# Start-up loads and norm statistics reordered, and the readiness table for the first block's interleaved projections re-timed

A Trainium2 kernel in Tile, reviewed for correctness before it was run.

## The reference

~~~python
import jax, jax.numpy as jnp
from jax import lax
import numpy as np
D_MODEL = 2048
BATCH = 1
SEQ = 256
DEPTH = 2
HEAD_DIM = 128
N_HEADS = D_MODEL // HEAD_DIM
BRANCH_WIDTH = N_HEADS * HEAD_DIM
DSWA_PATTERNS = ((128, 1), (512, 4), (2048, 16))
N_GROUPS = 3
DSWA_QBLOCK = 128
MOBA_BLOCK = 256
MOBA_TOPK = 3
MOBA_QCHUNK = 16
N_MIXERS = 2
N_A = (DEPTH + 1) // 2
N_B = DEPTH // 2
A_IN_WIDTH = (3 * N_GROUPS + 1) * BRANCH_WIDTH
B_IN_WIDTH = 4 * BRANCH_WIDTH
EPS = 1e-6
NEG = -1e30
kernel_name = "hybrid_dilated_moba_adaln_trunk"
def rms_norm(x, w):
    xf = x.astype(jnp.float32)
    y = xf * lax.rsqrt(jnp.mean(xf * xf, axis=-1, keepdims=True) + EPS) * w.astype(jnp.float32)
    return y.astype(x.dtype)
def alibi_slopes(n):
    return jnp.exp2(-8.0 * jnp.arange(1, n + 1, dtype=jnp.float32) / n)
def dilated_window_attention(q, k, v, window, dilation, slopes):
    B, S, H, Dh = q.shape
    steps = window // dilation
    QB = DSWA_QBLOCK
    L = S // dilation
    nq = -(-L // QB)
    Lp = nq * QB
    def to_residue(a):
        a = a.reshape(B, L, dilation, H, Dh).transpose(0, 2, 1, 3, 4)
        return jnp.pad(a, ((0, 0), (0, 0), (0, Lp - L), (0, 0), (0, 0)))
    def band(a):
        cur = a.reshape(B, dilation, nq, QB, H, Dh)
        prev = jnp.pad(a, ((0, 0), (0, 0), (QB, 0), (0, 0), (0, 0)))[:, :, :Lp]
        prev = prev.reshape(B, dilation, nq, QB, H, Dh)
        return jnp.concatenate([prev, cur], axis=3)
    qr, kr, vr = to_residue(q), to_residue(k), to_residue(v)
    qb = qr.reshape(B, dilation, nq, QB, H, Dh)
    kw, vw = band(kr), band(vr)
    s = jnp.einsum('brnqhd,brnkhd->brnhqk', qb, kw).astype(jnp.float32) * (Dh ** -0.5)
    qi = jnp.arange(QB)[:, None]
    ki = jnp.arange(2 * QB)[None, :]
    step = qi + QB - ki
    key_l = jnp.arange(nq)[:, None, None] * QB + ki[None] - QB
    ok = ((step >= 0) & (step <= steps))[None] & (key_l >= 0)
    bias = -slopes[:, None, None] * (step * dilation).astype(jnp.float32)
    s = jnp.where(ok[:, None], s + bias, NEG)
    lse = jax.nn.logsumexp(s, axis=-1)
    p = jnp.exp(s - lse[..., None]).astype(v.dtype)
    o = jnp.einsum('brnhqk,brnkhd->brnqhd', p, vw)
    def from_residue(a):
        tail = a.shape[4:]
        a = a.reshape((B, dilation, Lp) + tail)[:, :, :L]
        a = jnp.moveaxis(a, 1, 2)
        return a.reshape((B, S) + tail)
    return from_residue(o), from_residue(jnp.swapaxes(lse, 3, 4))
def dilated_mixer(h, w_in, slopes):
    B, S, _ = h.shape
    parts = jnp.split(h @ w_in, 3 * N_GROUPS + 1, axis=-1)
    heads = lambda a: a.reshape(B, S, N_HEADS, HEAD_DIM)
    outs, lses = [], []
    for g, (window, dilation) in enumerate(DSWA_PATTERNS):
        o, lse = dilated_window_attention(heads(parts[3 * g]), heads(parts[3 * g + 1]),
                                          heads(parts[3 * g + 2]), window, dilation, slopes)
        outs.append(o)
        lses.append(lse)
    alpha = jax.nn.softmax(jnp.stack(lses), axis=0)
    o = jnp.einsum('gbsh,gbshd->bshd', alpha, jnp.stack(outs).astype(jnp.float32))
    return o.reshape(B, S, BRANCH_WIDTH).astype(h.dtype) * jax.nn.silu(parts[-1])
def moba_attention(q, k, v, slopes):
    B, S, H, Dh = q.shape
    BLK = MOBA_BLOCK
    nblk = -(-S // BLK)
    Sp = nblk * BLK
    q, k, v = [jnp.pad(a, ((0, 0), (0, Sp - S), (0, 0), (0, 0))).transpose(0, 2, 1, 3)
               for a in (q, k, v)]
    scale = Dh ** -0.5
    qb = q.reshape(B, H, nblk, BLK, Dh)
    kb = k.reshape(B, H, nblk, BLK, Dh)
    vb = v.reshape(B, H, nblk, BLK, Dh)
    s = jnp.einsum('bhnqd,bhnkd->bhnqk', qb, kb).astype(jnp.float32) * scale
    dist = jnp.arange(BLK)[:, None] - jnp.arange(BLK)[None, :]
    s = jnp.where(dist >= 0, s - slopes[:, None, None, None] * dist.astype(jnp.float32), NEG)
    lse_own = jax.nn.logsumexp(s, axis=-1)
    o_own = jnp.einsum('bhnqk,bhnkd->bhnqd', jnp.exp(s - lse_own[..., None]).astype(v.dtype), vb)
    lse_own = lse_own.reshape(B, H, Sp)
    o_own = o_own.reshape(B, H, Sp, Dh).astype(jnp.float32)
    n_sel = min(MOBA_TOPK, nblk - 1)
    if n_sel == 0:
        o = o_own
    else:
        pos = jnp.arange(Sp)
        qblk = pos // BLK
        kmean = kb.astype(jnp.float32).mean(axis=3).astype(kb.dtype)
        gate = jnp.einsum('bhtd,bhnd->bhtn', q, kmean).astype(jnp.float32)
        past = jnp.arange(nblk)[None, :] < qblk[:, None]
        gate = jnp.where(past, gate, NEG)
        _, idx = lax.top_k(gate, n_sel)
        valid = jnp.arange(n_sel)[None, :] < qblk[:, None]
        QC = MOBA_QCHUNK
        nC = Sp // QC
        q_c = jnp.moveaxis(q.reshape(B, H, nC, QC, Dh), 2, 0)
        i_c = jnp.moveaxis(idx.reshape(B, H, nC, QC, n_sel), 2, 0)
        t_c = pos.reshape(nC, QC)
        v_c = valid.reshape(nC, QC, n_sel)
        bi = jnp.arange(B)[:, None, None, None]
        hi = jnp.arange(H)[None, :, None, None]
        def attend(args):
            qc, ic, tc, vc = args
            kg = kb[bi, hi, ic]
            vg = vb[bi, hi, ic]
            sc = jnp.einsum('bhqd,bhqnkd->bhqnk', qc, kg).astype(jnp.float32) * scale
            kpos = ic[..., None] * BLK + jnp.arange(BLK)
            dd = (tc[:, None, None] - kpos).astype(jnp.float32)
            sc = jnp.where(vc[:, :, None], sc - slopes[:, None, None, None] * dd, NEG)
            sc = sc.reshape(B, H, QC, n_sel * BLK)
            lse = jax.nn.logsumexp(sc, axis=-1)
            p = jnp.exp(sc - lse[..., None]).astype(v.dtype).reshape(B, H, QC, n_sel, BLK)
            return jnp.einsum('bhqnk,bhqnkd->bhqd', p, vg), lse
        o_sel, lse_sel = lax.map(attend, (q_c, i_c, t_c, v_c))
        o_sel = jnp.moveaxis(o_sel, 0, 2).reshape(B, H, Sp, Dh).astype(jnp.float32)
        lse_sel = jnp.moveaxis(lse_sel, 0, 2).reshape(B, H, Sp)
        m = jnp.logaddexp(lse_own, lse_sel)
        o = (jnp.exp(lse_own - m)[..., None] * o_own
             + jnp.exp(lse_sel - m)[..., None] * o_sel)
    return o.transpose(0, 2, 1, 3)[:, :S]
def moba_mixer(h, w_in, slopes):
    B, S, _ = h.shape
    q, k, v, z = jnp.split(h @ w_in, 4, axis=-1)
    heads = lambda a: a.reshape(B, S, N_HEADS, HEAD_DIM)
    o = moba_attention(heads(q), heads(k), heads(v), slopes)
    return o.reshape(B, S, BRANCH_WIDTH).astype(h.dtype) * jax.nn.silu(z)
def setup_inputs(seed: int = 0) -> dict:
    key = jax.random.key(seed)
    ks = jax.random.split(key, 10)
    f32 = jnp.float32
    x = jax.random.normal(ks[0], (BATCH, SEQ, D_MODEL), f32)
    c = jax.random.normal(ks[1], (BATCH, D_MODEL), f32)
    norm_w = 1.0 + 0.02 * jax.random.normal(ks[2], (DEPTH, D_MODEL), f32)
    mod_w = jax.random.normal(ks[3], (DEPTH, D_MODEL, 3 * D_MODEL), f32) * (0.5 * D_MODEL ** -0.5)
    mod_b = 0.02 * jax.random.normal(ks[4], (DEPTH, 3 * D_MODEL), f32)
    a_w_in = jax.random.normal(ks[5], (N_A, D_MODEL, A_IN_WIDTH), f32) * D_MODEL ** -0.5
    a_w_out = jax.random.normal(ks[6], (N_A, BRANCH_WIDTH, D_MODEL), f32) * BRANCH_WIDTH ** -0.5
    b_w_in = jax.random.normal(ks[7], (N_B, D_MODEL, B_IN_WIDTH), f32) * D_MODEL ** -0.5
    b_w_out = jax.random.normal(ks[8], (N_B, BRANCH_WIDTH, D_MODEL), f32) * BRANCH_WIDTH ** -0.5
    final_norm_w = 1.0 + 0.02 * jax.random.normal(ks[9], (D_MODEL,), f32)
    return {"x": x, "c": c, "norm_w": norm_w, "mod_w": mod_w, "mod_b": mod_b,
            "a_w_in": a_w_in, "a_w_out": a_w_out, "b_w_in": b_w_in, "b_w_out": b_w_out,
            "final_norm_w": final_norm_w}
def reference(x, c, norm_w, mod_w, mod_b, a_w_in, a_w_out, b_w_in, b_w_out, final_norm_w):
    slopes = alibi_slopes(N_HEADS)
    cond = jax.nn.silu(c)
    for i in range(DEPTH):
        mod = cond @ mod_w[i] + mod_b[i]
        shift, scale, gate = jnp.split(mod[:, None, :], 3, axis=-1)
        h = rms_norm(x, norm_w[i]) * (1.0 + scale) + shift
        j = i // N_MIXERS
        if i % N_MIXERS == 0:
            y = dilated_mixer(h, a_w_in[j], slopes) @ a_w_out[j]
        else:
            y = moba_mixer(h, b_w_in[j], slopes) @ b_w_out[j]
        x = x + gate * y
    return rms_norm(x, final_norm_w)
_drawn_inputs = setup_inputs
def setup_inputs(seed=0):
    import zlib
    import numpy as np
    out = dict(_drawn_inputs(seed))
    spreads = {}
    factors = {'norm_w': 8.0, 'mod_b': 4.903, 'final_norm_w': 2.791}
    for name, (base, spread) in spreads.items():
        noise = np.random.default_rng([zlib.crc32(name.encode()), seed]).standard_normal(out[name].shape)
        drawn = base * np.exp(spread * noise) if base else spread * noise
        out[name] = __import__('jax').numpy.asarray(drawn.astype(out[name].dtype))
    for name, factor in factors.items():
        out[name] = (out[name] * factor).astype(out[name].dtype)
    return out
~~~

## The kernel before

This version passed the check below.

~~~python
import itertools
import math
from contextlib import ExitStack
import numpy as np
import concourse.bass as bass
import concourse.tile as tile
from concourse import mybir
from concourse.masks import make_identity
from concourse._compat import with_exitstack
F32 = mybir.dt.float32
F32R = mybir.dt.float32r
AF = mybir.ActivationFunctionType
ALU = mybir.AluOpType
AX = mybir.AxisListType
P = 128
S = 256
D = 2048
KC = D // P
H = 16
DH = 128
EPS = 1e-6
SCALE = DH ** -0.5
GC = 512
NB = 4
SLOPES = [2.0 ** (-8.0 * (i + 1) / H) for i in range(H)]
MASKED = -1.0e33
def distance_masks():
    m = np.arange(P)
    def block(tq, tk, rule):
        d = tq[:, None] - tk[None, :]
        return np.where(rule(d), -d.astype(np.float32), np.float32(MASKED)).astype(np.float32)
    near = lambda d: (d >= 0) & (d <= 128)
    every = lambda n: (lambda d: (d >= 0) & (d % n == 0))
    even, odd, low, high = 2 * m, 2 * m + 1, m, m + P
    cols = [block(even, even, near), block(even, odd, near), block(even, even, every(4)), block(even, even, every(16)),
            block(odd, even, near), block(odd, odd, near)]
    cols += [block(q, k, lambda d: d >= 0) for q, k in ((low, low), (high, low), (high, high))]
    return np.ascontiguousarray(np.concatenate(cols, axis=1))
@with_exitstack
def trunk_kernel(ctx: ExitStack, tc: tile.TileContext, x, c, small_w, mod_t, weights, final_norm_w, dmask, out, laid_out):
    nc = tc.nc
    pool = lambda name, bufs, **k: ctx.enter_context(tc.tile_pool(name=name, bufs=bufs, **k))
    const = pool("const", 1)
    hpool = pool("hpool", 1)
    ypool = pool("ypool", 1)
    rawp = pool("rawp", 5)
    wp = pool("wp", NB)
    tp = pool("tp", 3)
    ptp = pool("ptp", 2)
    tmpp = pool("tmpp", 1)
    small = pool("small", 4)
    actp = pool("actp", 1)
    PS = bass.MemoryType.PSUM
    dram = pool("dram", 1, space=bass.MemoryType.DRAM)
    ps_acc = pool("ps_acc", 4, space=PS)
    ps_s = pool("ps_s", 1, space=PS)
    ps_t = pool("ps_t", 1, space=PS)
    ps_o = pool("ps_o", 1, space=PS)
    ps_y = pool("ps_y", 1, space=PS)
    ctx.enter_context(tc.manual_schedule())
    x_v = x[0].rearrange("(m a) d -> m a d", a=2)
    x_h = x[0].rearrange("(a p) d -> p a d", a=2)
    out_h = out[0].rearrange("(a p) d -> p a d", a=2)
    xnT = [ypool.tile([P, 8, S], F32, name=f"xnT{i}", tag=f"y{i}") for i in range(2)]
    xin = [ypool.tile([P, D], F32, name=f"xin{i}", tag=f"y{2 + i}") for i in range(2)]
    c_row = [actp.tile([P, 1024], F32, name=f"c{i}", tag=f"a{8 + i}") for i in range(2)]
    for i in range(2):
        nc.scalar.dma_start(c_row[i][0:1], c[:, i * 1024:(i + 1) * 1024])
    smalls = const.tile([P, 128], F32, name="smalls")
    nc.sync.dma_start(smalls, small_w)
    nwT, mbT = smalls[:, 0:2 * KC], smalls[:, 2 * KC:]
    gate = [const.tile([P, 1024], F32, name=f"gate{i}") for i in range(2)]
    dm = const.tile([P, 9 * P], F32, name="dm")
    ones = const.tile([P, P], F32, name="ones")
    nc.gpsimd.memset(ones, 1.0)
    ident = const.tile([P, P], F32, name="ident")
    make_identity(nc, ident)
    nhalf = const.tile([P, 2], F32, name="nhalf")
    nc.gpsimd.memset(nhalf, -0.5)
    cb = [const.tile([P, 512], F32, name=f"cb{i}") for i in range(4)]
    eps = const.tile([P, 1], F32, name="eps")
    nc.gpsimd.memset(eps, EPS)
    modq = const.tile([P, 96, 4], F32, name="modq")
    modc = const.tile([P, 96], F32, name="modc")
    sc0 = const.tile([P, KC], F32, name="sc0")
    abB = const.tile([P, KC], F32, name="abB")
    ssp = const.tile([P, 8], F32, name="ssp")
    ssb = const.tile([P, 2], F32, name="ssb")
    for i, (p, t) in enumerate(zip((ps_y, ps_t, ps_s, ps_o), "ytso")):
        pcb = p.tile([P, 512], F32, name="pcb", tag=t)
        nc.tensor.matmul(pcb, ones[0:1], c_row[i // 2][0:1, i % 2 * 512:(i % 2 + 1) * 512], start=True, stop=True)
        nc.scalar.activation(cb[i], pcb, AF.Silu)
    warm_ps = ps_acc.tile([P, GC], F32, name="acc", tag="acc")
    def warm(n):
        for _ in range(n):
            nc.tensor.matmul(warm_ps, ones, cb[0], start=True, stop=True, skip_group_check=True)
    slots = {}
    def slot(i, name, dtype=F32):
        if i < 12:
            return actp.tile([P, 1024], dtype, name=name, tag=f"a{i}")
        y = 2 + (i - 12) // 2
        if i % 2 == 0:
            slots[y] = ypool.tile([P, 2048], F32, name=f"ext{y}", tag=f"y{y}")
        return slots[y][:, (i % 2) * 1024:(i % 2 + 1) * 1024]
    early_raw = itertools.cycle((gate[0], gate[1], dm[:, 0:1024]))
    def mod_unit(layer, b, half):
        early = layer == 0 and b < 32 and b % 16 > 0
        raw = next(early_raw) if early else rawp.tile([P, 1024], F32, name="raw", tag="raw")
        nc.sync.dma_start(raw, mod_t[layer, b, half])
        m = 48 * layer + b
        for i in range(2):
            part, q = raw[:, i * 512:(i + 1) * 512], 2 * half + i
            nc.vector.tensor_tensor_reduce(part, part, cb[q], 1.0, 0.0 if q else mbT[:, m:m + 1],
                                           ALU.mult, ALU.add, modq[:, m, q:q + 1])
    def mod_sums(m, n, step=1):
        cols = slice(m, m + (n - 1) * step + 1, step)
        nc.vector.tensor_reduce(modc[:, cols], modq[:, cols], axis=AX.X, op=ALU.add)
    scratch = {}
    def gate_of(n):
        return gate[n // 2][:, n % 2 * 512:(n % 2 + 1) * 512]
    def gate_write(layer):
        scratch[layer] = dram.tile([KC, P], F32, name=f"gate_rows{layer}", tag=f"g{layer}")
        pt = ps_y.tile([P, 512], F32, name="pgt", tag="y")
        nc.tensor.transpose(pt[:KC, :P], modc[:, 48 * layer + 32:48 * layer + 48], ident)
        rows = small.tile([P, P], F32, name="grows", bufs=1)
        nc.scalar.activation(rows[:KC], pt[:KC, :P], AF.Copy)
        nc.gpsimd.dma_start(scratch[layer], rows[:KC])
    def gate_read(layer):
        for i in range(2):
            rows = scratch[layer][8 * i:8 * i + 8].rearrange("(o b) p -> o (b p)", o=1)
            nc.gpsimd.dma_start(gate[i], rows.to_broadcast([P, 1024]))
    def add_pieces(i0, i1, layer, part):
        for n in range(32):
            at(i0 + n * (i1 - i0) // 32, mod_unit, layer, 16 * part + n // 2, n % 2)
        if part == 2:
            at(i1 + 1, mod_sums, 48 * layer + 32, 16)
            at(i1 + 8, gate_write, layer)
            at(i1 + 10, gate_read, layer)
    def scale_b():
        mod_sums(48, 32)
        nc.vector.tensor_tensor(abB, modc[:, 64:80], nwT[:, KC:], op=ALU.mult)
    def rstd_of(ss, n):
        r = small.tile([P, 2], F32, name="rstd")
        nc.vector.tensor_scalar(r[:, :n], ss, 1.0 / D, EPS, op0=ALU.mult, op1=ALU.add)
        nc.gpsimd.tensor_tensor(r[:, :n], r[:, :n], nhalf[:, :n], op=ALU.pow)
        return r
    def split(dst, src):
        hi = dst[:, :, 0]
        nc.scalar.activation(hi, src, AF.Copy)
        nc.vector.tensor_tensor(dst[:, :, 1], src, hi.bitcast(F32), op=ALU.subtract)
    start_r = []
    def start_rstd(tt):
        ss = small.tile([P, 2], F32, name="ss0")
        sq = tmpp.tile([P, 1024], F32, name="sq", tag="tmp")
        st = small.tile([P, 1], F32, name="ss1")
        if tt == 0:
            for i in range(2):
                xi = xin[tt][:, i * 1024:(i + 1) * 1024]
                nc.vector.tensor_tensor_reduce(sq, xi, xi, 1.0, 0.0, ALU.mult, ALU.add, ss[:, i:i + 1])
            nc.vector.tensor_tensor(st, ss[:, 0:1], ss[:, 1:2], op=ALU.add)
            start_r.append(rstd_of(st, 1))
            return
        for i in range(2):
            nc.scalar.activation(sq, xin[tt][:, i * 1024:(i + 1) * 1024], AF.Square, accum_out=ss[:, i:i + 1])
            nc.scalar.activation(st, ss[:, i:i + 1], AF.Identity, scale=1.0 / D, bias=st if i else eps)
        r = small.tile([P, 2], F32, name="rstd")
        nc.gpsimd.tensor_tensor(r[:, 0:1], st, nhalf[:, 0:1], op=ALU.pow)
        start_r.append(r)
    def start_first(tt):
        xc = xin[tt][:, 0:P]
        nc.scalar.activation(xc, xc, AF.Copy, scale=start_r[tt][:, 0:1])
        if tt == 0:
            slots["first"] = ps_s.tile([P, 512], F32, name="pxt", tag="s")
        pt = slots["first"]
        nc.tensor.transpose(pt[:, tt * P:(tt + 1) * P], xc, ident)
        if tt == 1:
            nc.scalar.activation(xnT[0][:, 0], pt[:, 0:S], AF.Copy)
    def start_cols(g):
        return slice(max(4 * g, 1), 4 * g + 4)
    def start_scale(g, tt):
        k = start_cols(g)
        xc = xin[tt][:, k.start * P:k.stop * P]
        nc.gpsimd.tensor_scalar(xc, xc, start_r[tt][:, 0:1], None, op0=ALU.mult)
    def start_transpose(g, tt):
        ks = start_cols(g)
        n = ks.stop - ks.start
        pt = (ps_s, ps_o)[tt].tile([P, 512], F32, name="pxt", tag="so"[tt])
        for b in range(n):
            k = ks.start + b
            nc.tensor.transpose(pt[:, b * P:(b + 1) * P], xin[tt][:, k * P:(k + 1) * P], ident)
        nc.scalar.activation(xnT[g // 2][:, ks.start % 8:ks.start % 8 + n, tt * P:(tt + 1) * P],
                             pt[:, :n * P].rearrange("p (k t) -> p k t", k=n), AF.Copy)
    hA = hpool.tile([P, KC, 2, S], F32R, name="hA", tag="h")
    def rows_ready(k):
        mod_sums(k, 2, 16)
        sc, sh = sc0[:, k:k + 1], modc[:, k:k + 1]
        nc.vector.tensor_tensor(sc, modc[:, 16 + k:17 + k], nwT[:, k:k + 1], op=ALU.mult)
        src = xnT[k // 8][:, k % 8]
        hf = tmpp.tile([P, S], F32, name="hf", tag="tmp")
        if k:
            nc.scalar.activation(hA[:, k, 0], src, AF.Identity, scale=sc, bias=sh)
        else:
            nc.vector.tensor_scalar(hA[:, k, 0], src, sc, sh, op0=ALU.mult, op1=ALU.add)
        nc.scalar.activation(hf, src, AF.Identity, scale=sc, bias=sh)
        if k == 0:
            finish_converts(slice(0, 1))
        nc.vector.tensor_tensor(hA[:, k, 1], hf, hA[:, k, 0].bitcast(F32), op=ALU.subtract)
    def moving(ps, st, kcs, w, tts, first, last, halves=(0, 1)):
        wh, wl = w
        for tt in tts:
            for i, kc in zip(halves, kcs):
                o = ps[tt]
                hi, lo = (st(kc)[:, n, tt * P:(tt + 1) * P] for n in range(2))
                f, l = first and kc == kcs[0], last and kc == kcs[-1]
                nc.tensor.matmul(o, hi, wh[:, i], start=f, stop=False, skip_group_check=True)
                nc.tensor.matmul(o, hi, wl[:, i], start=False, stop=False, skip_group_check=True)
                nc.tensor.matmul(o, lo, wh[:, i], start=False, stop=l, skip_group_check=True)
    def stationary(ps, st, kc, w, i, first, last):
        wh, wl = w
        hi, lo = st(kc)[:, 0, :], st(kc)[:, 1, :]
        for h in range(4):
            o = ps[h // 2][:, h % 2 * S:(h % 2 + 1) * S]
            wc = slice(h * P, (h + 1) * P)
            nc.tensor.matmul(o, wh[:, i, wc], hi, start=first and h % 2 == 0, stop=False, skip_group_check=True)
            nc.tensor.matmul(o, wh[:, i, wc], lo, start=False, stop=False, skip_group_check=True)
            nc.tensor.matmul(o, wl[:, i, wc], hi, start=False, stop=last, skip_group_check=True)
    def stationary_heads(st, us, ws, hs, ps_of, low_first):
        cols = lambda h: slice(h * P, (h + 1) * P)
        parts = [(h, u, i) for h in hs for u in range(len(us)) for i in range(2)]
        def high():
            for h, u, i in parts:
                both = st(2 * us[u] + i).rearrange("p a t -> p (a t)")
                nc.tensor.matmul(ps_of(h), ws[u][0][:, i, cols(h)], both, start=us[u] == 0 and i == 0,
                                 stop=low_first and us[u] == 7 and i == 1, skip_group_check=True)
        def low():
            for h, u, i in parts:
                nc.tensor.matmul(ps_of(h)[:, 0:S], ws[u][1][:, i, cols(h)], st(2 * us[u] + i)[:, 0, :], start=False,
                                 stop=not low_first and us[u] == 7 and i == 1, skip_group_check=True)
        for f in (low, high) if low_first else (high, low):
            f()
    units, steps, tasks, first_tasks, conv = [], [], {}, {}, {}
    def add_unit(w, u, n0, hold=None, after=-1):
        return add_halves([(w, 2 * u, n0), (w, 2 * u + 1, n0)], hold, after)
    def add_halves(halves, hold=None, after=-1):
        laid_out.append(halves)
        units.append({"hold": hold, "after": after, "first": None, "last": None})
        return len(units) - 1
    def add_step(ns, pe):
        i = len(steps)
        steps.append((ns, pe))
        for n in ns if isinstance(ns, tuple) else (ns,):
            if units[n]["first"] is None:
                units[n]["first"] = i
            units[n]["last"] = i
        return i
    def at(i, f, *a):
        tasks.setdefault(i, []).append((f, a))
    def at_once(i, f, *a):
        first_tasks.setdefault(i, []).append((f, a))
    to_finish = []
    def convert(n, halves=False):
        raw = rawp.tile([P, 2, GC], F32, name="raw", tag="raw")
        nc.sync.dma_start(raw, weights[n].rearrange("p (c n) -> p c n", c=2))
        if units[n]["hold"] is None:
            wh = wp.tile([P, 2, GC], F32R, name="wh")
            wl = wp.tile([P, 2, GC], F32R, name="wl")
        else:
            wh, wl = (slot(i, "held", F32R).rearrange("p (c n) -> p c n", c=2) for i in units[n]["hold"])
        for c in [slice(0, 1), slice(1, 2)] if halves else [slice(0, 2)]:
            nc.scalar.activation(wh[:, c], raw[:, c], AF.Copy)
        to_finish.append((raw, wh, wl))
        conv[n] = (wh, wl)
    def finish_converts(c=slice(0, 2)):
        for raw, wh, wl in to_finish:
            nc.vector.tensor_tensor(wl[:, c], raw[:, c], wh[:, c].bitcast(F32), op=ALU.subtract)
        if c.stop == 2:
            to_finish.clear()
    def plan_conversions():
        ring, held, e, plan = [], {}, -1, {}
        for n, u in enumerate(units):
            if u["hold"] is None:
                free = max(u["after"], units[ring[-NB]]["last"] if len(ring) >= NB else -1)
                ring.append(n)
            else:
                free = max(u["after"], held.get(u["hold"][0], -1))
                held[u["hold"][0]] = u["last"]
            e = max(e, free, u["first"] - 8)
            plan.setdefault(e, []).append(n)
        return plan
    groups = {}
    def group_ps(key):
        if key not in groups:
            groups[key] = [ps_acc.tile([P, GC], F32, name="acc", tag="acc") for _ in range(2)]
        return groups[key]
    def head_ps(key, h):
        return groups.setdefault((key, h), None) or groups.update(
            {(key, h): ps_acc.tile([P, GC], F32, name="acc", tag="acc")}) or groups[key, h]
    act = {}
    ys = {}
    def act_of(l, j, p):
        if (l, j, p) not in act:
            act[l, j, p] = slot(slot_of(l, j, p), f"act{l}{j}{p}")
        return act[l, j, p]
    def heads_of(l, j, p):
        return act[l, j, p].rearrange("p (h t) -> p h t", h=4)
    def tokens_of(l, j, p, hh):
        return act[l, j, p].rearrange("p (a n) -> p a n", a=2)[:, :, hh * P:(hh + 1) * P]
    def y_of(l, j):
        if (l, j) not in ys:
            ys[l, j] = ypool.tile([P, 4, 2, S], F32R, name=f"y{l}{j}", tag=f"y{j}")
        return ys[l, j]
    def bias_exp(ps, dmc, slope, parts, t):
        n, w = len(parts), parts[-1].stop
        l, m, nm = (small.tile([P, 2], F32, name=i, bufs=8 if i == "l" else None) for i in ("l", "m", "nm"))
        nc.vector.scalar_tensor_tensor(t[:, :w], dmc, slope / SCALE, ps[:, :w], op0=ALU.mult, op1=ALU.add)
        for i, c in enumerate(parts):
            nc.vector.tensor_reduce(m[:, i:i + 1], t[:, c], axis=AX.X, op=ALU.max)
        nc.vector.tensor_scalar(nm[:, :n], m[:, :n], -SCALE, None, op0=ALU.mult)
        for i, c in enumerate(parts):
            nc.scalar.activation(t[:, c], t[:, c], AF.Exp, bias=nm[:, i:i + 1], scale=SCALE, accum_out=l[:, i:i + 1])
        return l
    def normalize(t, l, parts):
        n = len(parts)
        rl = small.tile([P, 2], F32, name="rl")
        nc.vector.reciprocal(rl[:, :n], l[:, :n])
        for i, c in enumerate(parts):
            nc.vector.tensor_scalar(t[:, c], t[:, c], rl[:, i:i + 1], None, op0=ALU.mult)
    def transpose_p(t, n):
        pt = ps_t.tile([P, 512], F32, name="pst", tag="t")
        for b in range(n):
            nc.tensor.transpose(pt[:, b * P:(b + 1) * P], t[:, b * P:(b + 1) * P], ident)
        pT = ptp.tile([P, 4, P], F32, name="pT")
        nc.scalar.activation(pT[:, :n], pt[:, :n * P].rearrange("p (b q) -> p b q", b=n), AF.Copy)
        return pT
    def item_a(j, hh, tt, base, offsets):
        st = {}
        head = 4 * j + hh
        tok = slice(tt * P, (tt + 1) * P)
        blocks = [(0, slice(0, S)), (1, tok), (2, tok)]
        order = blocks if tt == 0 else blocks[1:] + blocks[:1]
        parts = [slice(0, 512)]
        def s0():
            ps = ps_s.tile([P, 512], F32, name="pss", tag="s")
            n = 0
            for g, ks in order:
                w = ks.stop - ks.start
                nc.tensor.matmul(ps[:, n:n + w], heads_of("A", j, f"q{g}")[:, hh, tok],
                                 heads_of("A", j, f"k{g}")[:, hh, ks], start=True, stop=True)
                n += w
            st["t"] = tp.tile([P, 512], F32, name="t")
            st["l"] = bias_exp(ps, dm[:, 256 * tt:256 * tt + 512], SLOPES[head], parts, st["t"])
        def s1():
            normalize(st["t"], st["l"], parts)
        def s2():
            st["pT"] = transpose_p(st["t"], 4)
        def s3():
            po = ps_o.tile([P, 512], F32, name="po", tag="o")
            vs = []
            for g, ks in order:
                vs += [tokens_of("A", j, f"v{g}", hh)[:, a] for a in ((0, 1) if g == 0 else (tt,))]
            for n, vv in enumerate(vs):
                nc.tensor.matmul(po[:, 0:P], vv, st["pT"][:, n], start=n == 0, stop=n == 3)
            y = small.tile([P, S], F32, name="ysb", bufs=2)
            nc.vector.tensor_tensor(y[:, 0:P], po[:, 0:P], heads_of("A", j, "z")[:, hh, tok], op=ALU.mult)
            split(y_of("A", j)[:, hh:hh + 1, :, tt::2], y[:, None, 0:P])
        for n, f in zip(offsets, (s0, s1, s2, s3)):
            at(base + n, f)
    def item_b(j, hh, base, offsets):
        st = {}
        head = 4 * j + hh
        parts = [slice(0, P), slice(P, 3 * P)]
        def s0():
            ps = ps_s.tile([P, 512], F32, name="pss", tag="s")
            for tt, c in enumerate(parts):
                nc.tensor.matmul(ps[:, c], heads_of("B", j, "q")[:, hh, tt * P:(tt + 1) * P],
                                 heads_of("B", j, "k")[:, hh, :(tt + 1) * P], start=True, stop=True)
            st["t"] = tp.tile([P, 512], F32, name="t")
            st["l"] = bias_exp(ps, dm[:, 768:1152], SLOPES[head], parts, st["t"])
        def s1():
            normalize(st["t"], st["l"], parts)
        def s2():
            st["pT"] = transpose_p(st["t"], 3)
        def s3():
            v = tokens_of("B", j, "v", hh)
            po = ps_o.tile([P, 512], F32, name="po", tag="o")
            for tt in range(2):
                for a in range(tt + 1):
                    nc.tensor.matmul(po[:, tt * P:(tt + 1) * P], v[:, a], st["pT"][:, tt + a],
                                     start=a == 0, stop=a == tt)
            y = small.tile([P, S], F32, name="ysb", bufs=2)
            nc.vector.tensor_tensor(y, po[:, 0:S], heads_of("B", j, "z")[:, hh], op=ALU.mult)
            split(y_of("B", j)[:, hh:hh + 1], y[:, None])
        for n, f in zip(offsets, (s0, s1, s2, s3)):
            at(base + n, f)
    PARTS = ["v0", "v1", "v2", "z", "q0", "k0", "q1", "k1", "q2", "k2"]
    PARTS_B = ["v", "z", "q", "k"]
    COL = {"z": 9}
    for g in range(3):
        COL[f"q{g}"], COL[f"k{g}"], COL[f"v{g}"] = 3 * g, 3 * g + 1, 3 * g + 2
    COL_B = {"q": 0, "k": 1, "v": 2, "z": 3}
    SLOTS_A = [list(range(10)), [10, 11, 12, 13, 14, 15, 0, 1, 2, 3],
               [4, 5, 6, 7, 8, 9, 10, 11, 0, 1], [2, 3, 4, 5, 6, 7, 8, 9, 10, 11]]
    XI = [0, 1, 2, 3]
    HOLD = [(4, 5), (6, 7), (8, 9), (10, 11)]
    EARLY = 6
    def slot_of(l, j, p):
        return SLOTS_A[j][PARTS.index(p)] if l == "A" else 4 + (4 * j + PARTS_B.index(p)) % 8
    wA, wB = "a_w_in", "b_w_in"
    st_a = lambda kc: hA[:, kc]
    def product(p, key, st, n, u, first, last):
        def pe():
            moving(group_ps(key), st, (2 * u, 2 * u + 1), conv[n], (0, 1), first, last)
        return add_step(n, pe)
    def product_half(p, key, n, half, kc, first, last):
        def pe():
            if p[0] != "v":
                stationary(group_ps(key), st_a, kc, conv[n], half, first, last)
            else:
                moving(group_ps(key), st_a, (kc,), conv[n], (0, 1), first, last, (half,))
        return add_step(n, pe)
    def whole_part(l, j, p, st, w, col):
        key = (l, j, p)
        ns = [add_unit(w, u, col) for u in range(8)]
        def pe(us, hs, low_first):
            stationary_heads(st, us, [conv[ns[u]] for u in us], hs, lambda h: head_ps(key, h), low_first)
        def evac_head(h):
            ps = groups[key, h]
            dst = act_of(l, j, p)[:, h * S:(h + 1) * S]
            nc.scalar.activation(dst, ps[:, S:2 * S], AF.Copy)
            nc.vector.tensor_tensor(dst, dst, ps[:, 0:S], op=ALU.add)
            if p[0] == "z" and h == 3:
                nc.scalar.activation(act[l, j, p], act[l, j, p], AF.Silu)
        low_first = False
        for us in ((0, 1), (2,), (3,), (4,), (5,), (6, 7)):
            for hs in [(h,) for h in range(4)] if len(us) == 2 else [range(4)]:
                low_first = us[0] > 0 and not low_first
                i = add_step(tuple(ns[u] for u in us), lambda us=us, hs=hs, low_first=low_first: pe(us, hs, low_first))
                if us[-1] == 7:
                    at_once(i, evac_head, hs[0])
        return i
    def evac_visit(key, j, p, first):
        for n, ps in enumerate(groups[key]):
            dst = act_of("A", j, p)[:, n * GC:(n + 1) * GC]
            if first:
                nc.scalar.activation(dst, ps, AF.Copy)
            else:
                nc.vector.tensor_tensor(dst, dst, ps, op=ALU.add)
    def evac(l, j, p):
        for n, ps in enumerate(groups[l, j, p]):
            dst = act_of(l, j, p)[:, n * GC:(n + 1) * GC]
            nc.scalar.activation(dst, ps, AF.Silu if p[0] == "z" else AF.Copy)
    def silu_in_place(l, j, p):
        nc.scalar.activation(act[l, j, p], act[l, j, p], AF.Silu)
    first_parts = [(0, p) for p in PARTS] + [(1, p) for p in PARTS[:EARLY]]
    READY = [0]
    for n in (9, 9, 10, 11, 11) + (12,) * 10:
        READY.append(READY[-1] + n)
    done = [0] * len(first_parts)
    visits, t = [], 0
    while min(done) < KC:
        n_ready = sum(r <= t for r in READY)
        n = done.index(min(done)) if n_ready < KC else next(i for i, d in enumerate(done) if d < KC)
        k0 = done[n]
        while done[n] < KC and READY[done[n]] <= t:
            done[n] += 1
            t += 1
        visits.append((n, k0, done[n]))
    halves = [(v, n, k) for v, (n, k0, k1) in enumerate(visits) for k in range(k0, k1)]
    columns = lambda n: COL[first_parts[n][1]] * D + first_parts[n][0] * GC
    for i, (v, n, k) in enumerate(halves):
        if i % 2 == 0:
            m = add_halves([(wA, k2, columns(n2)) for _, n2, k2 in halves[i:i + 2]])
        (j, p), (_, k0, k1) = first_parts[n], visits[v]
        product_half(p, ("visit", v), m, i % 2, k, k == k0, k == k1 - 1)
        if k == k1 - 1:
            at_once(i, evac_visit, ("visit", v), j, p, k0 == 0)
            if k == KC - 1 and p == "z":
                at(i + 1, silu_in_place, "A", j, p)
            if (j, p) == (0, PARTS[-1]) and k == KC - 1:
                first_group_end = i
    for k in range(1, KC):
        i0, i1 = READY[k - 1], READY[k]
        for n in range(4):
            at(max(0, i1 - 4 - (3 - n) * (i1 - i0) // 4), mod_unit, 0, (16 if n < 2 else 0) + k, n % 2)
        at(i1 - 3, rows_ready, k)
    for i in range(6):
        at(4 + 3 * (i // 2) + i % 2, start_transpose, 1 + i // 2, i % 2)
    for tt in range(2):
        at(2, start_transpose, 0, tt)
    for j in range(1, 4):
        i0 = len(steps)
        for i in range(8):
            base = first_group_end + 2 + 3 * i if j == 1 else i0 + 1 + 2 * i
            item_a(j - 1, i // 2, i % 2, base, (0, 3, 5, 8) if j == 1 else (0, 1, 3, 5))
        for n, p in enumerate(PARTS[EARLY:] if j == 1 else PARTS):
            if p[0] != "v":
                whole_part("A", j, p, st_a, wA, COL[p] * D + j * GC)
                continue
            for u in range(8):
                m = add_unit(wA, u, COL[p] * D + j * GC)
                i = product(p, ("A", j, p), st_a, m, u, u == 0, u == 7)
            at_once(i, evac, "A", j, p)
    at(READY[-1] + 2, lambda: nc.sync.dma_start(dm, dmask))
    span = (len(halves), len(steps) - 12)
    for n, (layer, part) in enumerate(((0, 2), (1, 0), (1, 1))):
        add_pieces(*(span[0] + (n + k) * (span[1] - span[0]) // 3 for k in range(2)), layer, part)
    at(len(steps) - 8, scale_b)
    def out_steps(l, w, epilogue, hold):
        st = lambda kc: ys[l, kc // 4][:, kc % 4]
        def step(g, u, n=None, tts=(0, 1)):
            n = add_unit(w, u, g * GC) if n is None else n
            def pe():
                moving(group_ps(("o", l, g)), st, (2 * u, 2 * u + 1), conv[n], tts, u == 0, u == 7)
            return add_step(n, pe)
        b0 = len(steps)
        for g in range(2):
            for u in range(6):
                step(g, u)
        for u in (6, 7):
            for g in range(2):
                i = step(g, u)
                if u == 7:
                    at_once(i, epilogue, g, (0, 1))
        for u in range(8):
            i = step(2, u)
        at_once(i, epilogue, 2, (0, 1))
        b1 = len(steps) + 2
        both = 0 if hold else 4
        for u in range(both):
            step(3, u)
        ns = {u: add_unit(w, u, 3 * GC, HOLD[u] if hold and u < 4 else None, b0 + 12 if hold else -1) for u in range(both, 8)}
        for u in range(both, 8):
            mid = step(3, u, ns[u], (0,))
        for tt in range(2):
            at(b1, sums_before, tt)
        at_once(mid, epilogue, 3, (0,))
        for u in range(both, 8):
            i = step(3, u, ns[u], (1,))
        at_once(i, epilogue, 3, (1,))
        return b0, mid, i
    X = {}
    def load_x(g):
        X[g] = slot(XI[g], f"x{g}").rearrange("p (a n) -> p a n", a=2)
        nc.gpsimd.dma_start(X[g], x_h[:, :, g * GC:(g + 1) * GC])
    def epilogue(l):
        def f(g, tts):
            ps = groups["o", l, g]
            tmp = tmpp.tile([P, 2, GC], F32, name="tmp", tag="tmp")
            for tt in tts:
                nc.vector.tensor_tensor(tmp[:, tt], ps[tt], gate_of(g), op=ALU.mult)
            for tt in tts:
                nc.vector.tensor_tensor(X[g][:, tt], X[g][:, tt], tmp[:, tt], op=ALU.add)
                s = ssp[:, tt * 4 + g:tt * 4 + g + 1]
                if g < 3:
                    nc.scalar.activation(tmp[:, tt], X[g][:, tt], AF.Square, accum_out=s)
                else:
                    nc.vector.tensor_tensor_reduce(tmp[:, tt], X[g][:, tt], X[g][:, tt], 1.0 / D, ssb[:, tt:tt + 1],
                                                   ALU.mult, ALU.add, s)
        return f
    def sums_before(tt):
        st = small.tile([P, 1], F32, name="ss1")
        nc.vector.tensor_reduce(st, ssp[:, tt * 4:tt * 4 + 3], axis=AX.X, op=ALU.add)
        nc.vector.tensor_scalar(ssb[:, tt:tt + 1], st, 1.0 / D, EPS, op0=ALU.mult, op1=ALU.add)
    def total_rstd(tt):
        r = small.tile([P, 2], F32, name="rstd")
        nc.gpsimd.tensor_tensor(r[:, 0:1], ssp[:, tt * 4 + 3:tt * 4 + 4], nhalf[:, 0:1], op=ALU.pow)
        return r
    b0, mid, last = out_steps("A", "a_w_out", epilogue("A"), True)
    for i in range(8):
        item_a(3, i // 2, i % 2, b0 + i, (0, 1, 2, 4))
    at(b0 - 10, load_x, 0)
    at(b0 - 10, load_x, 1)
    at(b0 + 12, load_x, 2)
    at(b0 + 12, load_x, 3)
    hB_box = []
    rB, hfB = {}, {}
    def norm_b(tt):
        r = total_rstd(tt)
        rB[tt] = small.tile([P, P], F32, name="diag", bufs=2)
        nc.vector.tensor_scalar(rB[tt], ident, r[:, 0:1], None, op0=ALU.mult)
    def norm_transpose(tt, g):
        if not hB_box:
            hB_box.append(hpool.tile([P, KC, 2, S], F32R, name="hB", tag="h"))
        pt = (ps_s, ps_o, ps_t, ps_y)[g].tile([P, 512], F32, name="pxt", tag="soty"[g])
        for b in range(4):
            nc.tensor.matmul(pt[:, b * P:(b + 1) * P], X[g][:, tt, b * P:(b + 1) * P], rB[tt], start=True, stop=True)
        hf = tp.tile([P, 4, P], F32, name="t")
        n = 4 if tt == 0 and g < 2 else 3 - g % 2
        hs = tmpp.tile([P, 2, P], F32, name="hs", tag="tmp") if n < 4 else hf
        for b in range(4):
            k = 4 * g + b
            src, a, s = pt[:, b * P:(b + 1) * P], abB[:, k:k + 1], modc[:, 48 + k:49 + k]
            if b < n:
                nc.vector.tensor_scalar(hf[:, b], src, a, s, op0=ALU.mult, op1=ALU.add)
            else:
                nc.scalar.activation(hs[:, b - n], src, AF.Identity, scale=a, bias=s)
        hfB[tt, g] = (n, hf[:, :n], hs[:, :4 - n])
    def norm_split(tt, g):
        n, hf, hs = hfB[tt, g]
        split(hB_box[0][:, 4 * g:4 * g + n, :, tt * P:(tt + 1) * P], hf)
        if n < 4:
            split(hB_box[0][:, 4 * g + n:4 * g + 4, :, tt * P:(tt + 1) * P], hs)
    late_low = range(last - 2, last)
    for tt, i in enumerate((mid, last)):
        at_once(i, norm_b, tt)
        for g, n in enumerate((3, 5, 9, 11) if tt == 0 else (4, 5, 6, 8)):
            at_once(i + n, norm_transpose, tt, g)
            at(i + n, norm_split, tt, g)
    st_b = lambda kc: hB_box[0][:, kc]
    for j in range(4):
        i0 = len(steps)
        if j:
            for i in range(4):
                item_b(j - 1, i, i0 + 1 + 4 * i, (0, 1, 3, 5))
        for p in PARTS_B:
            col = COL_B[p] * D + j * GC
            if j == 0 and p == "v":
                ns = [add_unit(wB, u, col, HOLD[u] if u < 4 else None)
                      for u in range(8)]
                for tt in range(2):
                    for u, n in enumerate(ns):
                        def pe(n=n, u=u, tt=tt, key=("B", j, p)):
                            moving(group_ps(key), st_b, (2 * u, 2 * u + 1), conv[n], (tt,), u == 0, u == 7)
                        i = add_step(n, pe)
            elif p != "v":
                i = whole_part("B", j, p, st_b, wB, col)
                continue
            else:
                for u in range(8):
                    i = product(p, ("B", j, p), st_b, add_unit(wB, u, col), u, u == 0, u == 7)
            at_once(i, evac, "B", j, p)
        if j == 1:
            add_pieces(i0, i0 + 64, 1, 2)
    b0, mid, last = out_steps("B", "b_w_out", epilogue("B"), False)
    for i in range(4):
        item_b(3, i, b0 + 2 * i, (0, 1, 2, 4))
    fw = []
    def load_fw():
        for i in range(2):
            fw.append(slot(4 + i, f"fw{i}"))
            nc.gpsimd.dma_start(fw[i], final_norm_w[None, i * 1024:(i + 1) * 1024].to_broadcast([P, 1024]))
    at(b0, load_fw)
    def times_fw(g, tt):
        f = fw[g // 2][:, (g % 2) * GC:(g % 2 + 1) * GC]
        nc.vector.tensor_tensor(X[g][:, tt], X[g][:, tt], f, op=ALU.mult)
    def finish(tt):
        r = total_rstd(tt)
        times_fw(3, tt)
        for g in range(4):
            o = X[g][:, tt]
            if g == 1:
                nc.scalar.activation(o, o, AF.Copy, scale=r[:, 0:1])
            else:
                nc.vector.tensor_scalar(o, o, r[:, 0:1], None, op0=ALU.mult)
            (nc.scalar if g % 2 else nc.sync).dma_start(out_h[:, tt, g * GC:(g + 1) * GC], o)
    for n in range(6):
        at(mid - 5 + n, times_fw, n // 2, n % 2)
    at_once(mid, finish, 0)
    at_once(last, finish, 1)
    plan = plan_conversions()
    for tt in range(2):
        nc.sync.dma_start(xin[tt], x_v[:, tt])
    start_rstd(0)
    start_first(0)
    warm(2)
    for l in range(2):
        m1 = mbT[:, 48 * l + 16:48 * l + 32]
        nc.vector.tensor_scalar(m1, m1, 1.0, None, op0=ALU.add)
    for n in range(4):
        mod_unit(0, 16 if n < 2 else 0, n % 2)
    start_rstd(1)
    start_first(1)
    warm(1)
    for g in range(4):
        for tt in range(2):
            start_scale(g, tt)
    early = plan.pop(-1)
    convert(early[0], True)
    rows_ready(0)
    finish_converts(slice(1, 2))
    for n in early[1:]:
        convert(n)
        finish_converts()
    for i, (n, pe) in enumerate(steps):
        pe()
        for f, a in first_tasks.get(i, []):
            f(*a)
        if i not in late_low:
            finish_converts()
        for m in plan.get(i, []):
            convert(m)
        for f, a in tasks.get(i, []):
            f(*a)
_OUTS = [((1, S, D), "float32")]
def kernel(**inputs):
    import numpy as _np
    import concourse.bacc as _bacc
    import concourse.tile as _tile
    from concourse import mybir as _mybir
    from concourse.bass_utils import run_bass_kernel_spmd as _run
    nc = _bacc.Bacc("TRN2", target_bir_lowering=False, num_devices=1)
    arrays, args, laid_out = {}, [], []
    f32 = lambda a: _np.ascontiguousarray(a, dtype=_np.float32)
    n_units = sum(inputs[n].size for n in ("a_w_in", "a_w_out", "b_w_in", "b_w_out")) // (2 * P * GC)
    by_columns = lambda a: a.reshape(-1, P).T
    given = {
        "x": f32(inputs["x"]), "c": f32(inputs["c"]),
        "small_w": f32(_np.concatenate([by_columns(inputs["norm_w"]), by_columns(inputs["mod_b"])], axis=1)),
        "mod_t": f32(inputs["mod_w"].transpose(0, 2, 1).reshape(2, 48, P, 2, 1024).transpose(0, 1, 3, 2, 4)),
        "weights": _np.empty((n_units, P, 2 * GC), _np.float32),
        "final_norm_w": f32(inputs["final_norm_w"]), "dmask": distance_masks(),
    }
    for name, a in given.items():
        arrays[f"in_{name}_dram"] = a
        args.append(nc.dram_tensor(f"in_{name}_dram", a.shape, _mybir.dt.from_np(a.dtype), kind="ExternalInput").ap())
    for i, (shape, dtype) in enumerate(_OUTS):
        dt = _mybir.dt.from_np(_np.dtype(dtype))
        args.append(nc.dram_tensor(f"out_{i}_dram", shape, dt, kind="ExternalOutput").ap())
    with _tile.TileContext(nc) as tc:
        trunk_kernel(tc, *args, laid_out)
    assert len(laid_out) == n_units
    for n, halves in enumerate(laid_out):
        for i, (w, kc, n0) in enumerate(halves):
            given["weights"][n, :, i * GC:(i + 1) * GC] = inputs[w][0, kc * P:(kc + 1) * P, n0:n0 + GC]
    r = _run(nc, [arrays], core_ids=[0])
    return r.results[0]["out_0_dram"]
~~~

## The change

The change shortens the start of the kernel. The first half of `x` is loaded ahead of the small weights, and the second half only after two modulation loads. The second half's squared sum is split between VectorE and ScalarE, with `1/D` and `EPS` folded into the VectorE reduction, so the `eps` tile goes away. The `READY` table, which says when each normalised chunk of `hA` is available to the first sixteen projections, is re-timed to the new pace of those loads.

~~~diff
--- before.py
+++ after.py
@@ -66,9 +66,8 @@
     c_row = [actp.tile([P, 1024], F32, name=f"c{i}", tag=f"a{8 + i}") for i in range(2)]
     for i in range(2):
         nc.scalar.dma_start(c_row[i][0:1], c[:, i * 1024:(i + 1) * 1024])
     smalls = const.tile([P, 128], F32, name="smalls")
-    nc.sync.dma_start(smalls, small_w)
     nwT, mbT = smalls[:, 0:2 * KC], smalls[:, 2 * KC:]
     gate = [const.tile([P, 1024], F32, name=f"gate{i}") for i in range(2)]
     dm = const.tile([P, 9 * P], F32, name="dm")
     ones = const.tile([P, P], F32, name="ones")
@@ -77,10 +76,8 @@
     make_identity(nc, ident)
     nhalf = const.tile([P, 2], F32, name="nhalf")
     nc.gpsimd.memset(nhalf, -0.5)
     cb = [const.tile([P, 512], F32, name=f"cb{i}") for i in range(4)]
-    eps = const.tile([P, 1], F32, name="eps")
-    nc.gpsimd.memset(eps, EPS)
     modq = const.tile([P, 96, 4], F32, name="modq")
     modc = const.tile([P, 96], F32, name="modc")
     sc0 = const.tile([P, KC], F32, name="sc0")
     abB = const.tile([P, KC], F32, name="abB")
@@ -159,11 +156,13 @@
                 nc.vector.tensor_tensor_reduce(sq, xi, xi, 1.0, 0.0, ALU.mult, ALU.add, ss[:, i:i + 1])
             nc.vector.tensor_tensor(st, ss[:, 0:1], ss[:, 1:2], op=ALU.add)
             start_r.append(rstd_of(st, 1))
             return
-        for i in range(2):
-            nc.scalar.activation(sq, xin[tt][:, i * 1024:(i + 1) * 1024], AF.Square, accum_out=ss[:, i:i + 1])
-            nc.scalar.activation(st, ss[:, i:i + 1], AF.Identity, scale=1.0 / D, bias=st if i else eps)
+        sq2 = actp.tile([P, 1024], F32, name="sq2", tag="a7")
+        nc.vector.tensor_tensor_reduce(sq, xin[tt][:, 0:1024], xin[tt][:, 0:1024], 1.0 / D, EPS, ALU.mult, ALU.add,
+                                       ss[:, 0:1])
+        nc.scalar.activation(sq2, xin[tt][:, 1024:D], AF.Square, accum_out=ss[:, 1:2])
+        nc.scalar.activation(st, ss[:, 1:2], AF.Identity, scale=1.0 / D, bias=ss[:, 0:1])
         r = small.tile([P, 2], F32, name="rstd")
         nc.gpsimd.tensor_tensor(r[:, 0:1], st, nhalf[:, 0:1], op=ALU.pow)
         start_r.append(r)
     def start_first(tt):
@@ -452,9 +451,9 @@
     def silu_in_place(l, j, p):
         nc.scalar.activation(act[l, j, p], act[l, j, p], AF.Silu)
     first_parts = [(0, p) for p in PARTS] + [(1, p) for p in PARTS[:EARLY]]
     READY = [0]
-    for n in (9, 9, 10, 11, 11) + (12,) * 10:
+    for n in (10, 10, 11) + (12,) * 12:
         READY.append(READY[-1] + n)
     done = [0] * len(first_parts)
     visits, t = [], 0
     while min(done) < KC:
@@ -657,19 +656,22 @@
         at(mid - 5 + n, times_fw, n // 2, n % 2)
     at_once(mid, finish, 0)
     at_once(last, finish, 1)
     plan = plan_conversions()
-    for tt in range(2):
-        nc.sync.dma_start(xin[tt], x_v[:, tt])
+    nc.sync.dma_start(xin[0], x_v[:, 0])
+    nc.sync.dma_start(smalls, small_w)
     start_rstd(0)
     start_first(0)
     warm(2)
     for l in range(2):
         m1 = mbT[:, 48 * l + 16:48 * l + 32]
         nc.vector.tensor_scalar(m1, m1, 1.0, None, op0=ALU.add)
-    for n in range(4):
-        mod_unit(0, 16 if n < 2 else 0, n % 2)
+    mod_unit(0, 16, 0)
+    mod_unit(0, 0, 0)
+    nc.sync.dma_start(xin[1], x_v[:, 1])
     start_rstd(1)
+    mod_unit(0, 16, 1)
+    mod_unit(0, 0, 1)
     start_first(1)
     warm(1)
     for g in range(4):
         for tt in range(2):
~~~

## The check

The check is the build for the chip, then a run in the instruction-level simulator with its race detector on. The run must end, and the outputs must be finite and agree with the reference within bounds. The ways it can end:

A. it passes
B. a data race: two accesses to the same memory (SBUF, PSUM or DRAM) that nothing orders, a PSUM bank conflict among them
C. a semaphore race: a wait that different increments can meet, or an increment or clear that is not ordered with a wait and can change what the wait sees
D. deadlock or hang: instructions wait on each other for ever, whether the build finds the cycle, the simulator stops, or the run times out
E. NaN or inf turns up in an output or on the way
F. wrong values: finite, but they differ from the reference by more than the check allows
G. a read of memory that was never written or still holds another tile's data, or an access out of bounds
H. the build refuses the kernel: no space, an operand or instruction that the hardware rules do not allow, or a check of the builder such as low-precision accumulation
I. the chip stops the program with an error

## The review, before the run

**Start-up, found safe**
- `smalls` is now loaded after `xin[0]`. Its first reader is the `m1` add, which still comes later, and `mod_unit` and `rows_ready` follow that.
- `eps` had one reader, and that line is gone.
- The new reduction gives `ss[:, 0:1]` = sum/D + EPS. The epilogue already uses `tensor_tensor_reduce` with this scale. The Identity activation then adds `ss[:, 1:2]`/D, so the mean square is right.
- `sq2` takes tag `a7`, is never read, and is written before `act` A0 `k1` first takes that tag at step 7.
- `start_rstd(1)` still precedes `start_first(1)`, and `slots["first"]` keeps its PSUM bank with no other `ps_s` tile between.

**`READY`, local uses**
- It still has 16 entries: 0, 10, 20, 31, 43, … 163, 175. Since `READY[r]` ≤ 16r, no visit is empty and the loop ends.
- The four `mod_unit` tasks come at or before `i1 - 4`, `rows_ready(k)` at `i1 - 3`, and the first use of chunk k at `i1` or later.
- `start_transpose` ends at step 11. Slot 12, which reuses `xin`'s `y2`, is first written at step 16.
- `dm` is loaded at 177, after its last use as an early raw buffer.
- `plan_conversions` follows each unit's last step, so the weight ring adapts.

**`READY`, indirect use: `first_group_end`**

The visit loop decides when part 9, (0, `k2`), finishes, and this sets the base of block 0's attention items.

Old table: when all chunks are ready, t = 175. Parts 0–9 have done 10, 11, 12, 13, 14, 14, 15, 16, 7, 7. They finish at t = 216, so `first_group_end` = 215.

New table: the last visit before the drain is part 13, ending at t = 182. Parts 0–9 have done only 8, 8, 9, 10, 10, 11, 11, 12, 13, 13. Their remaining 55 halves bring t to 237, so `first_group_end` = 236.

The items use `base = first_group_end + 2 + 3 * i` with offsets (0, 3, 5, 8). For i = 7 the base is 259, with `s2` at 264 and `s3` at 267. For i = 6, `s3` is at 264. Each `s3` reads `tokens_of("A", j, f"v{g}", hh)`, which includes A0 `v0` in slot 0. In the old version the last such read was at 246.

The 256 halves always fill steps 0–255. The `whole_part` for A1 `q1` therefore takes steps 256–267, and its first `evac_head` is an `at_once` at 264. `SLOTS_A[1]` gives `q1` slot 0, so this evacuation makes a new tile under tag `a0`, in a pool with one buffer.

The new tile's first write thus stands at 264, ahead of `v0` reads at 264 and 267 in program order. The slot is not free until those reads are done. The reads for i = 7 need `pT`, copied by `nc.scalar.activation` in `s2`, a task of step 264 issued after the evacuation. The evacuation is also a ScalarE activation. The Trainium skill's TensorE page ("TensorE: Matmul & The Clock Gate") describes ScalarE's queue as strict FIFO, so the copy cannot overtake it.

The cycle is: evacuation → release of `v0` → `s3` matmul → `pT` copy → evacuation.

The old margin was 18 steps (246 against 264). The new one is −3. Only a scheduler free to move the items ahead of the evacuation would escape. The kernel enters `tc.manual_schedule()` and times its other slot reuses by step, such as `b0 + 12` for the held weights, which suggests program order is kept.

**Later blocks, found safe:** items of block j−1 end at `i0 + 20`. The first evacuation over one of their slots is at `i0 + 23`.

**Least trust:** the `READY` tuple, through `first_group_end`, against tag `a0`. The build should find the slot deadlock.

A 12%, B 2%, C 1%, D 76%, E 1%, F 2%, G 3%, H 3%, I 0%

Forecast: D

## The result

The version deadlocked.

~~~text
DeadlockException: Deadlock detected!
Tile actA1q1_4461 (needed by I-4462, InstActivation from kernel.py::428) is waiting for a slot of tag 'a0' of pool 'actp' (bufs=1); all of that tag's slots are held by actA0v0_245.
Tile raw_4576 (needed by I-4577, InstDMACopy from kernel.py::262) is waiting for a slot of tag 'raw' (without tag= or offset=, a tile's tag is its name) of pool 'rawp' (bufs=5); all of that tag's slots are held by raw_4444, raw_4501, raw_4515, raw_4520, raw_4554.
If the tiles on a line above must be live at the same time, raise bufs= for their tag or give some of them another tag.
  line 721, in kernel: with _tile.TileContext(nc) as tc:
~~~

## The repair

A later version passed the same check. Against the failing version:

~~~diff
--- before.py
+++ after.py
@@ -452,7 +452,7 @@
         nc.scalar.activation(act[l, j, p], act[l, j, p], AF.Silu)
     first_parts = [(0, p) for p in PARTS] + [(1, p) for p in PARTS[:EARLY]]
     READY = [0]
-    for n in (10, 10, 11) + (12,) * 12:
+    for n in (10, 10, 11, 11, 11) + (12,) * 6 + (11,) * 4:
         READY.append(READY[-1] + n)
     done = [0] * len(first_parts)
     visits, t = [], 0
~~~

## Why

The fault is in the new `READY` line, `for n in (10, 10, 11) + (12,) * 12:`. The table does more than time the chunks of `hA`. It also steers the visit loop, and that loop fixes `first_group_end`, the step in which part (0, `k2`) finishes. Block 0's attention items start from there: `base = first_group_end + 2 + 3 * i`, with offsets (0, 3, 5, 8).

**Counts for the three tables**

| Table | Last chunk ready | Drain starts at t | Halves left in parts 0–9 | `first_group_end` | `s3` of i = 7 |
|---|---|---|---|---|---|
| passing | 170 | 175 | 41 | 215 | 246 |
| failing | 175 | 182 | 55 | 236 | 267 |
| repaired | 169 | 177 | 47 | 223 | 254 |

In all three, the 256 halves fill steps 0–255. The first `whole_part` of block 1, `q1`, takes steps 256–267: four for units 0 and 1, four single-unit steps, four for units 6 and 7. Its first `evac_head` is therefore an `at_once` at 264 in every version. `SLOTS_A[1]` gives `q1` slot 0, which A0 `v0` holds. The readers of `v0` moved.

**Code order in the failing version**

1. The holder, `actA0v0_245`, comes first; its first write is at step 0 and its last is in the drain, at step 189.
2. At step 264 `evac_head(0)` runs `nc.scalar.activation(dst, ps[:, S:2 * S], AF.Copy)`, the first write of `actA1q1_4461`. Counting lines back from the diff's hunk header puts this on line 428, the line in the message. It is the waiter.
3. Later in step 264 come `s3` of i = 6, which reads `v0`, and `s2` of i = 7, which copies `pT` on ScalarE.
4. At step 267 comes `s3` of i = 7, the last reader of `v0`.

The waiter needs `v0` released, which needs the last `s3`. That `s3` needs the `pT` copy, which stands behind the waiter on ScalarE. None of these three can move.

The second line of the message fits as a consequence. Line 262 is the load in `convert`. The raw tiles it fills are released by a ScalarE copy and a VectorE subtraction, and such work issued after the stuck evacuation cannot proceed. If tile numbers follow code order, four of the five held raw tiles come after the waiter, so loads went on while ScalarE stood still. Which code made each of the five is not settled.

**The repair**

Its single changed line shortens the table's later entries. `s3` of i = 7 falls at 254 and every read of `v0` precedes the evacuation by ten steps or more. That cures the cycle for these numbers; it does not silence the check. No link between `first_group_end` and the reuse of slot 0 is added, so the margin remains a by-product of the table. All reads precede the evacuation while `first_group_end` is at most 232 (arithmetic, not run). The start-up edits (load order, `sq2`, the lost `eps`) are untouched by the repair and have no part in the fault.

The evidence does not settle what happens for values just above 232, where the `pT` copy would still precede the evacuation.

## On a chip

No program leaves the build, so nothing reaches a chip from this version. If the slot wait were simply dropped, the code shows that the evacuations of `q1`'s heads 1 and 3 would overwrite the columns of `v0` that `s3` of i = 7 reads, with no order against that read, so that item could take wrong values (not run).

## The review in hindsight

The review was right in letter and place. The deciding step was to follow `READY` past its local uses into the visit loop and to simulate both tables, which gave 215 and 236. It then set the last `v0` reads at 264 and 267 against an evacuation fixed at 264.

It closed the cycle through the `pT` copy of i = 7 on ScalarE, and the message names exactly that pair, `actA1q1` waiting on `actA0v0` for tag `a0`. The one link it could not close was whether `tc.manual_schedule()` keeps code order, and it said so. For the ScalarE part it leaned on the chip's FIFO queue, while the deadlock is found by the builder's ordering of instructions; this did not change the result. The stalled `rawp` ring, a consequence, was not foreseen.

## What to carry to other kernels

When a timing table feeds a loop that builds the schedule, recompute every step number derived from it, not only the uses beside it. Here a last chunk ready five steps later moved the last attention read 21 steps, and the repaired table, ready a step earlier than the original, still put it 8 steps later.

For each tag with one buffer, compare the step of the new tile's first write with the step of the old tile's last read, including the order within a step. If the write comes first, look for work on the same engine that the last read needs.
